# A change to a kernel

A Trainium2 kernel in raw Bass for eight cores. Each change is traced through the code before it is run; then its result is given, and at the end why.

## The inputs

From the reference program:

~~~python
D_MODEL = 1024
BATCH = 16
SEQ = 2048
DEPTH = 1
N_META = 16
POOL_WIDTH = 512
POOL_WINDOWS = (2, 4, 8, 16)
POOL_GROUP = POOL_WIDTH // len(POOL_WINDOWS)
HEAD_DIM = 64
N_HEADS = 8
N_KV_HEADS = 2
Q_PER_KV = N_HEADS // N_KV_HEADS
ATTN_WIDTH = N_HEADS * HEAD_DIM
KV_WIDTH = N_KV_HEADS * HEAD_DIM
WINDOW = 128
BLOCK = 128
ROT_DIM = HEAD_DIM // 4
ROPE_THETA = 500000.0
MIX_WIDTH = POOL_WIDTH + ATTN_WIDTH
IN_WIDTH = POOL_WIDTH + ATTN_WIDTH + 2 * KV_WIDTH
N_GROUPS = 4
EXPERTS_PER_GROUP = 4
N_EXPERTS = N_GROUPS * EXPERTS_PER_GROUP
TOP_K = 2
D_EXPERT = 256
EPS = 1e-6
NEG_INF = -1e30
kernel_name = "hymba_pool_swa_sink_hmoe"
def setup_inputs(seed: int = 0) -> dict:
    key = jax.random.key(seed)
    ks = jax.random.split(key, 20)
    f32 = jnp.float32
    n = lambda k, shape, s: jax.random.normal(k, shape, f32) * s
    return {
        "x": n(ks[0], (BATCH, SEQ, D_MODEL), 1.0),
        "meta_tokens": n(ks[1], (N_META, D_MODEL), 1.0),
        "attn_norm_gain": 1.0 + n(ks[2], (DEPTH, D_MODEL), 0.02),
        "w_in": n(ks[3], (DEPTH, D_MODEL, IN_WIDTH), D_MODEL ** -0.5),
        "w_pool": n(ks[4], (DEPTH, len(POOL_WINDOWS), POOL_GROUP, POOL_GROUP), POOL_GROUP ** -0.5),
        "pool_scale": 1.0 + n(ks[5], (DEPTH, POOL_WIDTH), 0.02),
        "q_norm_gain": 1.0 + n(ks[6], (DEPTH, HEAD_DIM), 0.02),
        "k_norm_gain": 1.0 + n(ks[7], (DEPTH, HEAD_DIM), 0.02),
        "attn_sinks": n(ks[8], (DEPTH, N_HEADS), 0.5),
        "w_out": n(ks[9], (DEPTH, MIX_WIDTH, D_MODEL), MIX_WIDTH ** -0.5),
        "ffn_norm_gain": 1.0 + n(ks[10], (DEPTH, D_MODEL), 0.02),
        "w_group_router": n(ks[11], (DEPTH, D_MODEL, N_GROUPS), D_MODEL ** -0.5),
        "w_expert_router": n(ks[12], (DEPTH, D_MODEL, N_EXPERTS), D_MODEL ** -0.5),
        "w_gate": n(ks[13], (DEPTH, N_EXPERTS, D_MODEL, D_EXPERT), D_MODEL ** -0.5),
        "w_up": n(ks[14], (DEPTH, N_EXPERTS, D_MODEL, D_EXPERT), D_MODEL ** -0.5),
        "w_down": n(ks[15], (DEPTH, N_EXPERTS, D_EXPERT, D_MODEL), D_EXPERT ** -0.5),
    }
~~~

## The kernel

This version passes the check below. Parts that the changes do not touch are left out, as marked.

~~~python
import math
import contextlib
import numpy as np
import concourse.bass as bass
import concourse.mybir as mybir
from concourse.bass_utils import run_bass_kernel_spmd
F32 = mybir.dt.float32
BF16 = mybir.dt.bfloat16
I32 = mybir.dt.int32
ALU = mybir.AluOpType
AF = mybir.ActivationFunctionType
AX = mybir.AxisListType
# ... lines 13 to 16 left out
NTT = NSEQ * SEQ // 128
TPS = SEQ // 128
NJ = 55
NC = 24
HROW = 1028
FAR = 8192.0
WROW = 8 * 512 + 2 * 1024
POOLW = (2, 4, 8, 16)
EPS = 1e-6
THETA = 500000.0
# ... lines 27 to 34 stand in the diff
    nc = bass.Bass("TRN2", target_bir_lowering=False)
    dr = {}
# ... lines 37 to 50 left out
    h1s = nc.dram_tensor("h1s", [NSEQ * SEQ, HROW], F32, kind="Internal").ap()
    wscr = nc.dram_tensor("wscr", [NE * 128, WROW], BF16, kind="Internal").ap()
    with contextlib.ExitStack() as st:
        def sb(name, shape, dt=F32):
            return st.enter_context(nc.sbuf_tensor(name, list(shape), dt))
        ident = sb("ident", [128, 128], BF16)
# ... lines 57 to 63 stand in the diff
        iota128 = sb("iota128", [128, 128], BF16)
# ... lines 65 to 70 stand in the diff
                    return s1.enter_context(nc.sbuf_tensor("p1_" + name, list(shape), dt))
                def sem(name):
                    return st.enter_context(nc.semaphore("p1_" + name))
                psum = s1.enter_context(nc.psum_tensor("p1_ps", [128, 4096], F32))
                def fb(b, lo, hi):
                    return psum[:, b * 512 + lo:b * 512 + hi]
# ... lines 77 to 99 left out
                LG = sb1("LG", [128, NTT, 20])
# ... lines 101 to 122 left out
                rD = [sb1("rD%d" % i, [128, 2, 4]) for i in range(2)]
                yt = [sb1("yt%d" % i, [128, 512], BF16) for i in range(2)]
# ... lines 125 to 135 stand in the diff
                l_stg = [sem("l_stg%d" % i) for i in range(4)]
# ... lines 137 to 143 stand in the diff
                    a_sin, a_esb, a_wpf, a_re = [
                        sem("a_" + n) for n in ("cast", "ss", "ln", "rs", "qk", "v", "u", "hl", "hs", "ed", "ep", "em",
                                                "sh", "lh", "rh", "sin", "esb", "wpf", "re")]
                d_id, d_trig, d_tab, d_negC, d_wr, d_wplT, d_wrr, d_wrm, d_mix, d_hr, d_qn, d_qkT, d_yT, d_md, d_mp, d_h1, \
                    d_rd, d_yt, d_lg, d_r, d_pro = [
                        sem("d_" + n) for n in ("id", "trig", "tab", "negC", "wr", "wplT", "wrr", "wrm", "mix", "hr", "qn", "qkT",
                                                "yT", "md", "mp", "h1", "rd", "yt", "lg", "r", "pro")]
                g_x0, g_pro, g_sq, g_rt, g_qfb, g_qfa = [sem("g_" + n) for n in ("x0", "pro", "sq", "rt", "qfb", "qfa")]
# ... lines 152 to 165 left out
                def sp(e):
                    e.dma_start(out=par[:], in_=dr["par"]).then_inc(l_par, 16)
                    for c in range(8):
                        if c >= 4:
                            e.wait_ge(a_cast, c - 3)
                        e.dma_start(out=wstg[:, c % 4, :], in_=dr["w_in"][c * 128:(c + 1) * 128, :]).then_inc(l_stg[c % 4], 16)
                        if c == 1:
                            e.dma_start(out=xt[0][:], in_=dr["xm"]).then_inc(l_xm, 16)
                        if c >= 4:
# ... lines 175 to 181 stand in the diff
                    for s in range(1, LAST + 2):
# ... lines 183 to 193 left out
                            gates(s // 8 - 2)
# ... lines 195 to 203 stand in the diff
                        if s == 2:
# ... lines 205 to 230 left out
                        if 0 <= tb < NTT:
                            first = tb % TPS == 0
# ... lines 233 to 259 left out
                        if a <= NTT:
# ... lines 261 to 264 left out
                                e.wait_ge(a_v, a)
# ... lines 266 to 271 stand in the diff
                                ins = e.matmul(fb(0, 0, 512), lhsT=xT[a % NXT][:, k, :], rhs=win[:, k, 512:1024], start=(k == 0), stop=(k == 7))
# ... lines 273 to 289 left out
                        if 0 <= tb < NTT:
# ... lines 291 to 295 left out
                            for g in range(2):
                                for b in range(4):
                                    o_ = fb(4 + g, b * 65, b * 65 + 65)
# ... lines 299 to 304 left out
                        if 0 <= tc < NTT:
# ... lines 306 to 313 left out
                            if a <= NTT:
# ... lines 315 to 320 stand in the diff
                                               start=(j == 0), stop=(j == 7))
# ... lines 322 to 331 left out
                        if a <= NTT:
# ... lines 333 to 335 left out
                                e.wait_ge(a_u, a)
# ... lines 337 to 342 stand in the diff
                            e.wait_ge(l_par, 16)
                        e.wait_ge(l_stg[c % 4], 16 * (c // 4 + 1))
                        e.activation(out=win[:, c, 0:1280], in_=wstg[:, c % 4, :], func=AF.Copy, scale=ag_t[:, c:c + 1]).then_inc(a_cast, 1)
                    def scale_x(n):
# ... lines 347 to 354 left out
                        e.activation(out=rs, in_=ss, func=AF.Ln, scale=1.0 / D, bias=eps_t[:]).then_inc(a_ln, 1)
                        e.wait_ge(a_ln, n + 1)
                        e.activation(out=rs, in_=rs, func=AF.Exp, scale=-0.5).then_inc(a_rs, 1)
# ... lines 358 to 360 left out
                    e.activation(out=sinT, in_=tA, func=AF.Sin, scale=2 * math.pi).then_inc(a_sin, 1)
                    e.wait_ge(d_trig, 2)
                    e.activation(out=cosT, in_=tA, func=AF.Sin, scale=2 * math.pi).then_inc(a_sin, 1)
# ... lines 364 to 368 left out
                    for s in range(0, LAST + 2):
# ... lines 370 to 385 left out
                        if a <= NTT:
# ... lines 387 to 391 left out
                            e.activation(out=qk[a % 2][:], in_=psum[:, 0:640], func=AF.Copy, scale=rs).then_inc(a_qk, 1)
# ... lines 393 to 399 left out
                            e.activation(out=vdst, in_=fb(1, 128, 256).rearrange("p (g d) -> p g d", g=2), func=AF.Copy, scale=rs).then_inc(a_v, 1)
                        if a + 1 <= NTT:
                            scale_x(a + 1)
                        if 0 <= th < NTT:
                            ss, rs, rsx = sth[th % 3][:, 0:1], sth[th % 3][:, 1:2], AUX[:, th, 0:1]
# ... lines 405 to 407 left out
                            e.activation(out=rs, in_=ss, func=AF.Ln, scale=1.0 / D, bias=eps_t[:]).then_inc(a_lh, 1)
# ... lines 409 to 411 left out
                            e.activation(out=rsx, in_=rs, func=AF.Exp, scale=-0.5).then_inc(a_rh, 1)
                        if a <= NTT:
                            e.wait_ge(d_hr, a + 1)
# ... lines 415 to 422 stand in the diff
                            else:
                                e.wait_ge(d_r, NROUTE * b + R_D21)
                                e.activation(out=RB[:, :, 55:56], in_=RB[:, :, 54:55], func=AF.Exp).then_inc(a_re, 1)
                        if a <= NTT:
# ... lines 427 to 430 left out
                            e.activation(out=ub[:], in_=fb(2, 0, 512), func=AF.Copy, scale=stx[a % 3][:, 1:2]).then_inc(a_u, 1)
                    e.wait_ge(d_r, NROUTE * 3 + R_GEXP)
                    e.activation(out=RB[:, :, 28:32], in_=RB[:, :, 28:32], func=AF.Exp).then_inc(a_re, 1)
                    e.wait_ge(d_r, NROUTE * 3 + R_D21)
                    e.activation(out=RB[:, :, 55:56], in_=RB[:, :, 54:55], func=AF.Exp).then_inc(a_re, 1)
                def dve(e):
                    npro = [0]
                    def chain(ins):
                        npro[0] += 1
                        ins.then_inc(d_pro, 1)
                        e.wait_ge(d_pro, npro[0])
# ... lines 442 to 488 left out
                    nr = [0]
                    def rop(ins):
                        ins.then_inc(d_r, 1)
                        nr[0] += 1
                    def route(b, part):
                        g0 = 8 * b
                        L = LG[:, g0:g0 + 8, :]
                        gl = L[:, :, 0:4]
                        el = L[:, :, 4:20].rearrange("p t (g e) -> p t g e", g=4)
                        b4, b44 = [128, 8, 4], [128, 8, 4, 4]
                        def c(lo, hi):
                            return RB[:, :, lo:hi]
                        gmax, gwm, gsum, gprob = c(20, 21), c(21, 22), c(22, 23), c(23, 24)
                        goh, gexp, tmp, ig = c(24, 28), c(28, 32), c(32, 48), c(48, 52)
                        m1, m2, d21, aa = c(52, 53), c(53, 54), c(54, 55), c(55, 56)
                        oh1, msk, oh2, den = c(56, 60), c(60, 64), c(64, 68), c(68, 69)
                        om1, om2, lt, ww, tt, uu = c(69, 70), c(70, 71), c(71, 72), c(72, 74), c(74, 76), c(76, 78)
# ... lines 506 to 511 stand in the diff
                            rop(e.tensor_tensor(out=oh, in0=oh, in1=first, op=ALU.mult))
                            e.wait_ge(d_r, nr[0])
                            rop(e.tensor_reduce(out=om, in_=oh, axis=AX.X, op=ALU.max))
                            e.wait_ge(d_r, nr[0])
# ... lines 516 to 537 stand in the diff
                            e.wait_ge(d_r, nr[0])
                            rop(e.tensor_reduce(out=m1, in_=ig, axis=AX.X, op=ALU.max))
                            e.wait_ge(d_r, nr[0])
                            rop(e.tensor_tensor(out=oh1, in0=ig, in1=m1.to_broadcast(b4), op=ALU.is_ge))
                        elif part == 3:
                            only_first(oh1, om1)
                            e.wait_ge(d_r, nr[0])
                            rop(e.scalar_tensor_tensor(out=msk, in0=oh1, scalar=-1e30, in1=ig, op0=ALU.mult, op1=ALU.add))
                        elif part == 4:
                            e.wait_ge(d_r, nr[0])
                            rop(e.tensor_reduce(out=m2, in_=msk, axis=AX.X, op=ALU.max))
# ... lines 549 to 559 stand in the diff
                            e.wait_ge(d_r, nr[0])
                            rop(e.tensor_tensor(out=w1, in0=den, in1=gprob, op=ALU.mult))
                            e.wait_ge(d_r, nr[0])
                            rop(e.tensor_tensor(out=w2, in0=w1, in1=aa, op=ALU.mult))
                            e.wait_ge(d_r, nr[0])
                            rop(e.tensor_tensor(out=tt, in0=ww, in1=lt.to_broadcast([128, 8, 2]), op=ALU.mult))
                            e.wait_ge(d_r, nr[0])
                            rop(e.tensor_tensor(out=uu, in0=ww, in1=tt, op=ALU.subtract))
                            e.wait_ge(d_r, nr[0])
                            rop(e.tensor_tensor(out=AUX[:, g0:g0 + 8, 1:2], in0=c(74, 75), in1=c(77, 78), op=ALU.add))
                            rop(e.tensor_tensor(out=AUX[:, g0:g0 + 8, 2:3], in0=c(75, 76), in1=c(76, 77), op=ALU.add))
                        elif part == 6:
                            rop(e.tensor_tensor(out=mm, in0=oh1, in1=oh2, op=ALU.add))
                            e.wait_ge(d_r, nr[0])
                            for i, (one, two) in enumerate(((c(78, 79), c(79, 81)), (c(79, 80), c(80, 82)), (c(81, 82), RB[:, :, 78:82:2]))):
                                rop(e.tensor_tensor(out=p6[:, :, 2 * i:2 * i + 2], in0=one.to_broadcast([128, 8, 2]), in1=two, op=ALU.mult))
                            e.wait_ge(d_r, nr[0])
                            rop(e.tensor_tensor(out=A24[:, g0:g0 + 8, :].rearrange("p t (g c) -> p t g c", g=4),
                                                in0=goh.unsqueeze(3).to_broadcast([128, 8, 4, 6]),
                                                in1=p6.unsqueeze(2).to_broadcast([128, 8, 4, 6]), op=ALU.mult))
                        elif part == 7:
                            if b == 0:
                                e.wait_ge(g_pro, G_TAB)
# ... lines 583 to 588 stand in the diff
                            e.wait_ge(p_fold, 1)
                            e.tensor_tensor(out=wplT[:].rearrange("p (g c) -> p g c", g=4), in0=hb(4, 0, 512).rearrange("p (g c) -> p g c", g=4),
                                            in1=ps_t.unsqueeze(2).to_broadcast([128, 4, 128]), op=ALU.mult).then_inc(d_wplT, 1)
# ... lines 592 to 595 left out
                        if 0 <= tb < NTT:
# ... lines 597 to 602 left out
                            e.tensor_tensor(out=PT3, in0=PT3, in1=mask_d[:].unsqueeze(1).to_broadcast([128, 8, 128]), op=ALU.mult).then_inc(d_md, 1)
                            if tb % TPS:
                                e.wait_ge(a_ep, nprev(tb))
                                PT3 = PTp[tb % 2].rearrange("p (h t) -> p h t", h=8)
                                e.tensor_tensor(out=PT3, in0=PT3, in1=mask_p[:].unsqueeze(1).to_broadcast([128, 8, 128]), op=ALU.mult).then_inc(d_mp, 1)
# ... lines 608 to 615 left out
                        if 0 <= tb < NTT:
# ... lines 617 to 625 left out
                            e.reciprocal(out=rD[tb % 2][:], in_=rD[tb % 2][:]).then_inc(d_rd, 1)
                            e.wait_ge(d_rd, 2 * tb + 2)
                            e.tensor_tensor(out=yt[tb % 2][:].rearrange("p (b g d) -> p g b d", b=4, g=2), in0=ph[:, :, :, 0:64],
                                            in1=rD[tb % 2][:].unsqueeze(3).to_broadcast([128, 2, 4, 64]), op=ALU.mult).then_inc(d_yt, 1)
                        if 0 <= tc < NTT:
# ... lines 631 to 634 left out
                            e.tensor_tensor(out=h1t[tc % NH][:], in0=psum[:, 3072:4096], in1=xt[(tc + 1) % NX][:], op=ALU.add).then_inc(d_h1, 1)
# ... lines 636 to 648 left out
                        if 0 <= tc < NTT:
# ... lines 650 to 655 stand in the diff
                                e.wait_ge(g_qfb, a - 1)
                                e.wait_ge(g_rt, 3 * (a - 1))
                            e.tensor_tensor(out=qn[a % 2][:], in0=qk[a % 2][:].rearrange("p (h d) -> p h d", h=10),
                                            in1=hs[a % 2][:].unsqueeze(2).to_broadcast([128, 10, 64]), op=ALU.mult).then_inc(d_qn, 1)
# ... lines 660 to 667 stand in the diff
                    ng = [0]
                    def step(ins):
# ... lines 670 to 765 left out
        def moe():
            with contextlib.ExitStack() as s1:
                def sb1(name, shape, dt=F32):
                    return s1.enter_context(nc.sbuf_tensor("moe_" + name, list(shape), dt))
                def sem(name):
                    return st.enter_context(nc.semaphore("moe_" + name))
                psum = s1.enter_context(nc.psum_tensor("moe_ps", [128, 4096], F32))
                def fb(b, lo, hi):
                    return psum[:, b * 512 + lo:b * 512 + hi]
                def hb(b, lo, hi):
                    return psum[:, b * 512:(b + 1) * 512].bitcast(BF16)[:, lo:hi]
                NROW = 6
                wpl = [[sb1("wpl%d%d" % (r, x), [128, WROW], BF16) for x in range(2)] for r in range(3)]
                hrow = [sb1("hrow%d" % i, [128, HROW]) for i in range(NROW)]
                mb = [sb1("mb%d" % i, [128, 1024], BF16) for i in range(2)]
                mT = [sb1("mT%d" % i, [128, 8, 128], BF16) for i in range(3)]
                sg = [sb1("sg%d" % i, [128, 256]) for i in range(2)]
# ... lines 783 to 832 stand in the diff
                        e.indirect_dma_start(out=hrow[j % NROW][:, :], out_offset=None, in_=h1s,
                                             in_offset=bass.IndirectOffsetOnAxis(ap=tok[:, turn_of[j]:turn_of[j] + 1], axis=0),
                                             bounds_check=last_row, oob_is_err=False).then_inc(l_row[j % NROW], 16)
                    def scatter(j):
                        e.wait_ge(d_add, j + 1)
                        e.indirect_dma_start(out=out, out_offset=bass.IndirectOffsetOnAxis(ap=tok[:, turn_of[j]:turn_of[j] + 1], axis=0),
                                             in_=ybuf[j % 3][:, :], in_offset=None,
                                             bounds_check=last_row, oob_is_err=False).then_inc(o_y[j % 3], 16)
                    def weights(j):
                        if j >= 3:
                            e.wait_ge(p_dn, 2 * (j - 2))
                        t = turn_of[j]
                        for x in range(2):
# ... lines 846 to 856 stand in the diff
                        if j >= 1:
# ... lines 858 to 860 left out
                        if j + NROW - 1 < NJ:
                            gather(j + NROW - 1)
                    scatter(NJ - 1)
# ... lines 864 to 889 stand in the diff
                            e.wait_ge(d_mb, j + 1)
# ... lines 891 to 947 left out
                def act(e):
# ... lines 949 to 953 left out
                    def turned(j, x):
                        e.wait_ge(p_th, 2 * j + x + 1)
# ... lines 956 to 961 stand in the diff
                        if j < NJ:
                            silu(j, 0)
# ... lines 964 to 1022 stand in the diff
                    e.tensor_copy(out=tok[:], in_=tokf[:]).then_inc(d_tok, 1)
                    def norm(j):
                        e.wait_ge(l_row[j % NROW], 16 * (j // NROW + 1))
# ... lines 1026 to 1028 left out
                        e.scalar_tensor_tensor(out=mb[j % 2][:], in0=h[:, 0:1024], scalar=h[:, 1024:1025], in1=fgb[:],
                                               op0=ALU.mult, op1=ALU.mult).then_inc(d_mb, 1)
# ... lines 1031 to 1035 left out
                    def hidden(j, x):
# ... lines 1037 to 1039 left out
                        e.scalar_tensor_tensor(out=hid[x][:], in0=sg[x][:], scalar=hrow[j % NROW][:, 1025 + x:1026 + x], in1=fb(2 + x, 256, 512),
                                               op0=ALU.mult, op1=ALU.mult).then_inc(d_hid, 1)
                    def add(j):
# ... lines 1043 to 1132 left out
    return np.concatenate(outs, axis=0)
~~~

## The check

Each version is built for the chip and then run in the instruction-level simulator with its race detector on. The run must end, and the outputs must be finite and agree with the reference within bounds. A version can fail by a data race, a semaphore race, a deadlock, NaN or inf, wrong values, a read of memory that it has not written, or a refusal by the build. The simulator fills memory that was never written with NaN and refuses most reads of bytes that still belong to an earlier tile.

## Change 1, to the kernel above

~~~diff
--- before.py
+++ after.py
@@ -27,8 +27,10 @@
 INV_FREQ = [1.0 / (THETA ** (i / 8.0)) for i in range(8)]
 LAST = NTT + 3
 NX, NXT, NH = 7, 4, 3
-NROUTE = 45
-R_GEXP, R_D21, R_GATES = 4, 20, 32
+NROUTE = 46
+KPLACE = 6
+R_GEXP, R_D21, R_GATES = 8, 19, 33
+R_LAST_A24, R_LAST_GATES = 3 * 46 + 27, 3 * 46 + 38
 def nprev(t):
     return t - t // TPS
 def build_nc():
@@ -57,7 +59,7 @@
         tri = sb("tri", [128, 128], BF16)
         ones128 = sb("ones128", [128, 128], BF16)
         A24 = sb("A24", [128, NTT, NC], BF16)
-        Acum = sb("Acum", [128, NTT + 1, NC], BF16)
+        Acum = sb("Acum", [128, NTT - 7, NC], BF16)
         AUX = sb("AUX", [128, NTT, 4])
         fgb = sb("fgb", [128, 1024])
         iota55 = sb("iota55", [128, NJ])
@@ -65,6 +67,13 @@
         i128 = sb("i128", [128, NTT])
         pcol = sb("pcol", [128, 1])
         steps = sb("steps", [128, 2, NC], BF16)
+        spare = sb("spare", [128, 5120])
+        lo1 = spare[:].bitcast(BF16)[:, 0:4096].rearrange("p (i q) -> p i q", i=NTT)
+        hi0 = sb("hi0", [128, NTT])
+        baseb = sb("baseb", [128, NC], BF16)
+        widx = sb("widx", [128, 2, NJ], I32)
+        run_first = (0, 19, 37)
+        o_aux = st.enter_context(nc.semaphore("o_aux"))
         def phase1():
             with contextlib.ExitStack() as s1:
                 def sb1(name, shape, dt=F32):
@@ -125,11 +134,25 @@
                 yT = [sb1("yT%d" % i, [128, 512], BF16) for i in range(2)]
                 mixT = [sb1("mixT%d" % i, [128, 512], BF16) for i in range(2)]
                 h1t = [sb1("h1t%d" % i, [128, 1024]) for i in range(NH)]
-                wstg = sb1("wstg", [128, 4, 1280])
+                wstg = spare[:].rearrange("p (a b) -> p a b", a=4)
+                small = sb1("small", [128, 8])
+                smalli = sb1("smalli", [128, 1], I32)
+                dcol = sb1("dcol", [128, 2])
+                ntb = sb1("ntb", [128, 1], BF16)
+                ntri = sb1("ntri", [128, NC], BF16)
+                cls = sb1("cls", [128, 2 * NJ], BF16)
+                exf = sb1("exf", [128, 2, NJ])
+                same = sb1("same", [128, 2, NJ])
+                wif = sb1("wif", [128, 2, NJ])
+                rk = sb1("rk", [128, 8, NC])
+                rank8 = sb1("rank8", [128, 8])
+                hif8 = sb1("hif8", [128, 8])
+                hii8 = sb1("hii8", [128, 8], I32)
+                lo8 = sb1("lo8", [128, 8])
                 posi = sb1("posi", [128, 17], I32)
                 posf = sb1("posf", [128, 17])
                 wo1 = PT
-                woT = wstg[:].rearrange("p a b -> p (a b)").bitcast(BF16)[:, 0:8192].rearrange("p (k c) -> p k c", k=8)
+                woT = spare[:].bitcast(BF16)[:, 0:8192].rearrange("p (k c) -> p k c", k=8)
                 ag_t, fgc, ps_t = par[:, 0:8], par[:, 8:16], par[:, 16:20]
                 wrs = par[:, 20:180].rearrange("p (k n) -> p k n", k=8)
                 l_xm, l_par, l_fg, l_wp, l_wo1, l_wo2, l_woT = [sem("l_" + n) for n in ("xm", "par", "fg", "wp", "wo1", "wo2", "woT")]
@@ -137,7 +160,10 @@
                 l_x = [sem("l_x%d" % i) for i in range(NX)]
                 l_xT = [sem("l_xT%d" % i) for i in range(NXT)]
                 o_h = [sem("o_h%d" % i) for i in range(NH)]
-                o_w, o_aux = sem("o_w"), sem("o_aux")
+                o_w = sem("o_w")
+                p_step, p_cnt, p_rank, p_base, p_cls = [sem("p_" + n) for n in ("step", "cnt", "rank", "base", "cls")]
+                d_c, d_cls, d_rk, d_lo = [sem("d_" + n) for n in ("c", "cls", "rk", "lo")]
+                (C_DCOL, C_CNT, C_INT, C_FLT, C_NTB, C_NTRI, C_START) = range(1, 8)
                 p_q, p_u, p_tqk, p_sd, p_sp, p_sm, p_pl, p_pv, p_ty, p_wo, p_rt, p_fold = [
                     sem("p_" + n) for n in ("q", "u", "tqk", "sd", "sp", "sm", "pl", "pv", "ty", "wo", "rt", "fold")]
                 a_cast, a_ss, a_ln, a_rs, a_qk, a_v, a_u, a_hl, a_hs, a_ed, a_ep, a_em, a_sh, a_lh, a_rh, \
@@ -175,7 +201,7 @@
                             e.dma_start(out=xt[c - 3][:], in_=dr["x"][(c - 4) * 128:(c - 3) * 128, :]).then_inc(l_x[c - 3], 16)
                     e.dma_start(out=fgb[:], in_=dr["fg"].partition_broadcast(128)).then_inc(l_fg, 16)
                     def gates(b):
-                        e.wait_ge(d_r, NROUTE * b + R_GATES)
+                        e.wait_ge(d_r, NROUTE * b + R_GATES if b < 3 else R_LAST_GATES)
                         with nc.allow_non_contiguous_dma(reason="four numbers of a row"):
                             e.dma_start(out=h1s[b * 1024:(b + 1) * 1024, 1024:1028].rearrange("(t p) c -> p t c", p=128),
                                         in_=AUX[:, 8 * b:8 * b + 8, :]).then_inc(o_aux, 16)
@@ -195,9 +221,17 @@
                     gates(3)
                     for i in range(NH):
                         e.wait_ge(o_h[i], 16 * ((NTT - i + NH - 1) // NH))
-                    e.wait_ge(o_aux, 16 * 4)
                     e.wait_ge(l_fg, 16)
                 def pe(e):
+                    def rank(b):
+                        for i in range(8 * b, 8 * b + 8):
+                            o_ = fb(0 if b == 3 else 1, 280 + i % 8 * NC, 280 + (i % 8 + 1) * NC)
+                            e.matmul(o_, lhsT=tri[:], rhs=A24[:, i, :], start=True, stop=False)
+                            if b == 3:
+                                for n in range(24, i):
+                                    e.matmul(o_, lhsT=ones128[:], rhs=A24[:, n, :], start=False, stop=False)
+                            ins = e.matmul(o_, lhsT=ones128[:], rhs=Acum[:, min(i, 24), :], start=False, stop=True)
+                        ins.then_inc(p_rank, 1)
                     e.wait_ge(d_id, 1)
                     for s in range(0, LAST + 1):
                         a, tb, tc = s, s - 3, s - 4
@@ -266,6 +300,8 @@
                             e.wait_ge(l_xT[a % NXT], 16 * (a // NXT + 1))
                             if tc >= 1:
                                 e.wait_ge(d_lg, tc)
+                            if s in (21, 29):
+                                e.wait_ge(d_rk, KPLACE * (s // 8 - 2) + 1)
                             for k in range(8):
                                 e.matmul(fb(1, 0, 276), lhsT=xT[a % NXT][:, k, :], rhs=win[:, k, 1024:1300], start=(k == 0), stop=(k == 7))
                             for k in range(8):
@@ -315,6 +351,9 @@
                                 e.wait_ge(a_v, a + 1)
                             elif tc >= 1:
                                 e.wait_ge(d_lg, tc)
+                            if s in (20, 28):
+                                e.wait_ge(d_r, NROUTE * (s // 8 - 1))
+                                rank(s // 8 - 2)
                             for j in range(8):
                                 src = mixT if j < 4 else yT
                                 ins = e.matmul(fb(1, 480, 500), lhsT=src[tc % 2][:, j % 4 * 128:(j % 4 + 1) * 128], rhs=wrm[:, j, :],
@@ -337,6 +376,24 @@
                             for k in range(8):
                                 ins = e.matmul(fb(2, 0, 512), lhsT=xT[a % NXT][:, k, :], rhs=win[:, k, 0:512], start=(k == 0), stop=(k == 7))
                             ins.then_inc(p_u, 1)
+                    for t in range(2):
+                        ins = e.matmul(fb(4, t, t + 1)[0:NC, :], lhsT=steps[:, t, :], rhs=ones128[:, 0:1], start=True, stop=True)
+                    ins.then_inc(p_step, 1)
+                    e.wait_ge(d_r, NROUTE * 3)
+                    e.wait_ge(d_lo, 2)
+                    e.wait_ge(d_lg, NTT)
+                    rank(2)
+                    e.wait_ge(d_r, R_LAST_A24)
+                    e.matmul(fb(5, 0, 1)[0:NC, :], lhsT=Acum[:, 24, :], rhs=ones128[:, 0:1], start=True, stop=False)
+                    for i in range(24, NTT):
+                        ins = e.matmul(fb(5, 0, 1)[0:NC, :], lhsT=A24[:, i, :], rhs=ones128[:, 0:1], start=False, stop=(i == NTT - 1))
+                    ins.then_inc(p_cnt, 1)
+                    rank(3)
+                    e.wait_ge(d_c, C_NTRI)
+                    e.matmul(fb(2, 0, NC), lhsT=ones128[0:NC, :], rhs=ntri[0:NC, :], start=True, stop=True).then_inc(p_base, 1)
+                    e.matmul(fb(2, 32, 33)[0:NC, :], lhsT=tri[0:NC, 0:NC], rhs=ntb[0:NC, :], start=True, stop=True).then_inc(p_base, 1)
+                    e.wait_ge(d_cls, 1)
+                    e.matmul(fb(6, 0, 2 * NJ), lhsT=ones128[0:NC, :], rhs=cls[0:NC, :], start=True, stop=True).then_inc(p_cls, 1)
                 def act(e):
                     def wcast(c):
                         if c == 0:
@@ -415,8 +472,8 @@
                             e.activation(out=hs[a % 2][:], in_=hs[a % 2][:], func=AF.Ln, scale=1.0 / 64, bias=eps_t[:]).then_inc(a_hl, 1)
                             e.wait_ge(a_hl, a + 1)
                             e.activation(out=hs[a % 2][:], in_=hs[a % 2][:], func=AF.Exp, scale=-0.5).then_inc(a_hs, 1)
-                        if s >= 13 and s % 8 in (5, 1):
-                            b, second = divmod(s - 13, 8)
+                        if s >= 14 and s % 8 in (6, 1):
+                            b, second = divmod(s - 14, 8)
                             if not second:
                                 e.wait_ge(d_r, NROUTE * b + R_GEXP)
                                 e.activation(out=RB[:, :, 28:32], in_=RB[:, :, 28:32], func=AF.Exp).then_inc(a_re, 1)
@@ -506,6 +563,7 @@
                         mm, p6 = c(78, 82), c(82, 88)
                         w1, w2 = c(72, 73), c(73, 74)
                         tmp4 = tmp.rearrange("p t (g e) -> p t g e", g=4)
+                        rsx = AUX[:, g0:g0 + 8, 0:1]
                         first = wt4[:].unsqueeze(1).to_broadcast(b4)
                         def only_first(oh, om):
                             e.wait_ge(d_r, nr[0])
@@ -516,22 +574,18 @@
                             rop(e.tensor_tensor(out=oh, in0=oh, in1=om.to_broadcast(b4), op=ALU.is_equal))
                         if part == 0:
                             e.wait_ge(d_lg, g0 + 8)
-                            e.wait_ge(a_rh, g0 + 8)
                             if b:
                                 e.wait_ge(d_r, nr[0])
-                            rop(e.tensor_tensor(out=L, in0=L, in1=AUX[:, g0:g0 + 8, 0:1].to_broadcast([128, 8, 20]), op=ALU.mult))
-                            e.wait_ge(d_r, nr[0])
                             rop(e.tensor_reduce(out=gmax, in_=gl, axis=AX.X, op=ALU.max))
                             e.wait_ge(d_r, nr[0])
                             rop(e.tensor_tensor(out=goh, in0=gl, in1=gmax.to_broadcast(b4), op=ALU.is_ge))
                             rop(e.tensor_tensor(out=gexp, in0=gl, in1=gmax.to_broadcast(b4), op=ALU.subtract))
                         elif part == 1:
                             only_first(goh, gwm)
-                            e.wait_ge(a_re, 2 * b + 1)
-                            rop(e.tensor_reduce(out=gsum, in_=gexp, axis=AX.X, op=ALU.add))
-                            e.wait_ge(d_r, nr[0])
-                            rop(e.reciprocal(out=gprob, in_=gsum))
+                            e.wait_ge(d_r, nr[0])
                             rop(e.tensor_tensor(out=tmp4, in0=el, in1=goh.unsqueeze(3).to_broadcast(b44), op=ALU.mult))
+                            e.wait_ge(a_rh, g0 + 8)
+                            rop(e.tensor_tensor(out=gexp, in0=gexp, in1=rsx.to_broadcast(b4), op=ALU.mult))
                         elif part == 2:
                             e.wait_ge(d_r, nr[0])
                             rop(e.tensor_reduce(out=ig, in_=tmp.rearrange("p t (g e) -> p t e g", g=4), axis=AX.X, op=ALU.add))
@@ -549,11 +603,16 @@
                             e.wait_ge(d_r, nr[0])
                             rop(e.tensor_tensor(out=oh2, in0=msk, in1=m2.to_broadcast(b4), op=ALU.is_ge))
                             rop(e.tensor_tensor(out=d21, in0=m2, in1=m1, op=ALU.subtract))
+                            e.wait_ge(d_r, nr[0])
+                            rop(e.tensor_tensor(out=d21, in0=d21, in1=rsx, op=ALU.mult))
                             only_first(oh2, om2)
                         elif part == 5:
+                            e.wait_ge(a_re, 2 * b + 2)
                             e.wait_ge(d_r, nr[0])
                             rop(e.tensor_tensor(out=lt, in0=om1, in1=om2, op=ALU.is_gt))
-                            e.wait_ge(a_re, 2 * b + 2)
+                            rop(e.tensor_reduce(out=gsum, in_=gexp, axis=AX.X, op=ALU.add))
+                            e.wait_ge(d_r, nr[0])
+                            rop(e.reciprocal(out=gprob, in_=gsum))
                             rop(e.tensor_scalar(out=den, in0=aa, scalar1=1.0, scalar2=None, op0=ALU.add))
                             e.wait_ge(d_r, nr[0])
                             rop(e.reciprocal(out=den, in_=den))
@@ -583,6 +642,25 @@
                             for i in range(g0, g0 + 8):
                                 e.wait_ge(d_r, nr[0])
                                 rop(e.tensor_tensor(out=Acum[:, i + 1, :], in0=Acum[:, i, :], in1=A24[:, i, :], op=ALU.add))
+                    nk = [0]
+                    def kop(ins):
+                        nk[0] += 1
+                        ins.then_inc(d_rk, 1)
+                        e.wait_ge(d_rk, nk[0])
+                    def ranks(b):
+                        g0 = 8 * b
+                        e.wait_ge(p_rank, b + 1)
+                        kop(e.tensor_tensor(out=rk[:], in0=fb(0 if b == 3 else 1, 280, 472).rearrange("p (i c) -> p i c", c=NC),
+                                            in1=A24[:, g0:g0 + 8, :], op=ALU.mult))
+                    def places(b):
+                        g0 = 8 * b
+                        kop(e.tensor_reduce(out=rank8[:], in_=rk[:], axis=AX.X, op=ALU.add))
+                        kop(e.tensor_scalar(out=hif8[:], in0=rank8[:], scalar1=1.0 / 128, scalar2=-0.498, op0=ALU.mult, op1=ALU.add))
+                        kop(e.tensor_copy(out=hii8[:], in_=hif8[:]))
+                        kop(e.tensor_copy(out=hi0[:, g0:g0 + 8], in_=hii8[:]))
+                        kop(e.scalar_tensor_tensor(out=lo8[:], in0=hi0[:, g0:g0 + 8], scalar=-128.0, in1=rank8[:], op0=ALU.mult, op1=ALU.add))
+                        e.tensor_tensor(out=lo1[:, g0:g0 + 8, :], in0=iota128[:].unsqueeze(1).to_broadcast([128, 8, 128]),
+                                        in1=lo8[:].unsqueeze(2).to_broadcast([128, 8, 128]), op=ALU.is_equal).then_inc(d_lo, 1)
                     for s in range(0, LAST + 1):
                         a, tb, tc = s, s - 3, s - 4
                         if s == 2:
@@ -650,6 +728,8 @@
                             e.wait_ge(p_rt, tc + 1)
                             e.wait_ge(a_v, tc + 2)
                             e.tensor_tensor(out=LG[:, tc, :], in0=fb(1, 480, 500), in1=LG[:, tc, :], op=ALU.add).then_inc(d_lg, 1)
+                            if s in (20, 28):
+                                ranks(s // 8 - 2)
                         if a <= NTT:
                             e.wait_ge(a_hs, a + 1)
                             if a >= 2:
@@ -660,8 +740,50 @@
                         if s >= 12:
                             b, part = divmod(s - 12, 8)
                             route(b, part)
-                    for part in range(8):
+                        if s in (20, 28):
+                            places(s // 8 - 2)
+                    for part in (0, 1, 2, 3, 4, 6):
                         route(3, part)
+                    def chain2(ins, val):
+                        ins.then_inc(d_c, 1)
+                        e.wait_ge(d_c, val)
+                    e.wait_ge(p_step, 1)
+                    chain2(e.tensor_copy(out=dcol[0:NC, :], in_=fb(4, 0, 2)[0:NC, :]), C_DCOL)
+                    sm = [small[0:NC, i:i + 1] for i in range(4)]
+                    e.wait_ge(p_cnt, 1)
+                    chain2(e.tensor_scalar(out=sm[0], in0=fb(5, 0, 1)[0:NC, :], scalar1=1.0 / 128, scalar2=127.0 / 128 - 0.499,
+                                           op0=ALU.mult, op1=ALU.add), C_CNT)
+                    chain2(e.tensor_copy(out=smalli[0:NC, :], in_=sm[0]), C_INT)
+                    chain2(e.tensor_copy(out=sm[2], in_=smalli[0:NC, :]), C_FLT)
+                    chain2(e.tensor_copy(out=ntb[0:NC, :], in_=sm[2]), C_NTB)
+                    chain2(e.tensor_scalar(out=ntri[0:NC, :], in0=tri[0:NC, 0:NC], scalar1=sm[2], scalar2=None, op0=ALU.mult), C_NTRI)
+                    ranks(2)
+                    places(2)
+                    e.wait_ge(p_base, 2)
+                    chain2(e.tensor_copy(out=sm[3], in_=fb(2, 32, 33)[0:NC, :]), C_START)
+                    for t in range(2):
+                        ins = e.tensor_scalar(out=cls[0:NC, t * NJ:(t + 1) * NJ], in0=iota55[0:NC, :], scalar1=sm[3],
+                                              scalar2=dcol[0:NC, t:t + 1], op0=ALU.is_ge, op1=ALU.mult)
+                    ins.then_inc(d_cls, 1)
+                    e.tensor_copy(out=baseb[:], in_=fb(2, 0, NC))
+                    route(3, 5)
+                    n = [C_START]
+                    def then(ins):
+                        n[0] += 1
+                        ins.then_inc(d_c, 1)
+                        e.wait_ge(d_c, n[0])
+                    e.wait_ge(p_cls, 1)
+                    then(e.tensor_copy(out=exf[:].rearrange("p x t -> p (x t)"), in_=fb(6, 0, 2 * NJ)))
+                    then(e.tensor_tensor(out=same[:, :, 1:NJ], in0=exf[:, :, 1:NJ], in1=exf[:, :, 0:NJ - 1], op=ALU.is_equal))
+                    for t in run_first:
+                        ins = e.memset(same[:, :, t:t + 1], 0.0)
+                    then(ins)
+                    then(e.tensor_scalar(out=wif[:], in0=exf[:], scalar1=128.0, scalar2=pcol[:], op0=ALU.mult, op1=ALU.add))
+                    then(e.tensor_scalar(out=same[:], in0=same[:], scalar1=FAR, scalar2=-1.0, op0=ALU.mult, op1=ALU.add))
+                    then(e.tensor_tensor(out=wif[:], in0=wif[:], in1=same[:], op=ALU.add))
+                    e.tensor_copy(out=widx[:], in_=wif[:])
+                    ranks(3)
+                    places(3)
                 def pool(e):
                     def made(ins):
                         ins.then_inc(g_pro, 1)
@@ -783,50 +905,27 @@
                 hid = [sb1("hid%d" % i, [128, 256], BF16) for i in range(2)]
                 hidT = [sb1("hidT%d" % i, [128, 256], BF16) for i in range(2)]
                 ybuf = [sb1("ybuf%d" % i, [128, 1024]) for i in range(3)]
-                small = sb1("small", [128, 8])
-                smalli = sb1("smalli", [128, 1], I32)
-                dcol = sb1("dcol", [128, 2])
-                ntb = sb1("ntb", [128, 1], BF16)
-                ntri = sb1("ntri", [128, NC], BF16)
-                base = sb1("base", [128, NC])
-                cls = sb1("cls", [128, 2 * NJ], BF16)
-                slotm = sb1("slotm", [128, NTT, NC])
-                slot = sb1("slot", [128, NTT])
+                slotm = sb1("slotm", [128, NTT, NC], BF16)
                 hif = sb1("hif", [128, NTT])
-                hii = sb1("hii", [128, NTT], I32)
-                lo = sb1("lo", [128, NTT])
                 hi1 = sb1("hi1", [128, NTT, NJ], BF16)
                 hiA = sb1("hiA", [128, NTT, NJ], BF16)
                 hiB = sb1("hiB", [128, NTT, NJ], BF16)
-                lo1 = sb1("lo1", [128, NTT, 128], BF16)
-                exf = sb1("exf", [128, 2, NJ])
-                same = sb1("same", [128, 2, NJ])
-                wif = sb1("wif", [128, 2, NJ])
-                widx = sb1("widx", [128, 2, NJ], I32)
                 tokf = sb1("tokf", [128, NJ])
                 tokp = sb1("tokp", [128, NJ])
                 tok = sb1("tok", [128, NJ], I32)
                 l_w = [[sem("l_w%d%d" % (r, x)) for x in range(2)] for r in range(3)]
                 l_row = [sem("l_row%d" % i) for i in range(NROW)]
                 o_y = [sem("o_y%d" % i) for i in range(3)]
-                g_zero, d_c, d_cls, d_widx, d_lo, d_hi, d_tok = [
-                    sem(n) for n in ("g_zero", "d_c", "d_cls", "d_widx", "d_lo", "d_hi", "d_tok")]
-                p_step, p_cnt, p_rank, p_base, p_cls, p_tok = [sem("p_" + n) for n in ("step", "cnt", "rank", "base", "cls", "tok")]
+                a_zero, d_hi1, d_hi, a_hi, d_c, d_tok, p_tok = [sem(n) for n in ("a_zero", "d_hi1", "d_hi", "a_hi", "d_c", "d_tok", "p_tok")]
                 p_t, p_gu, p_th, p_dn = [sem("p_" + n) for n in ("t", "gu", "th", "dn")]
                 a_sg, a_hT = sem("a_sg"), sem("a_hT")
                 d_mb, d_mT, d_hid, d_add = sem("d_mb"), sem("d_mT"), sem("d_hid"), sem("d_add")
-                (C_DCOL, C_CNT, C_INT, C_FLT, C_NTB, C_NTRI, C_START) = range(1, 8)
-                first = (0, 19, 37, NJ)
-                turn_of = [first[i % 3] + i // 3 for i in range(NJ)]
+                turn_of = [run_first[i % 3] + i // 3 for i in range(NJ)]
                 def pool(e):
                     bounds = [e.alloc_register("last%d" % i) for i in range(2)]
                     e.reg_mov(bounds[0], NSEQ * SEQ - 1)
                     e.reg_mov(bounds[1], NE * 128 - 1)
                     last_row, last_weight = [e.snap(r, donate=True) for r in bounds]
-                    for i in range(NROW):
-                        ins = e.memset(hrow[i][:], 0.0)
-                    ins.then_inc(g_zero, 1)
-                    e.wait_ge(g_zero, 1)
                     def gather(j):
                         if j >= NROW:
                             e.wait_ge(d_add, j - NROW + 1)
@@ -846,11 +945,14 @@
                             e.indirect_dma_start(out=wpl[j % 3][x][:, :], out_offset=None, in_=wscr,
                                                  in_offset=bass.IndirectOffsetOnAxis(ap=widx[:, x, t:t + 1], axis=0),
                                                  bounds_check=last_weight, oob_is_err=False).then_inc(l_w[j % 3][x], 16)
-                    e.wait_ge(d_widx, 1)
                     weights(0)
+                    e.wait_ge(o_aux, 16 * 4)
+                    e.wait_ge(a_zero, 1)
+                    e.wait_ge(d_tok, 1)
+                    for j in range(3):
+                        gather(j)
                     weights(1)
-                    e.wait_ge(d_tok, 1)
-                    for j in range(NROW - 1):
+                    for j in range(3, NROW - 1):
                         gather(j)
                     weights(2)
                     for j in range(NJ):
@@ -864,26 +966,13 @@
                     for i in range(3):
                         e.wait_ge(o_y[i], 16 * ((NJ - i + 2) // 3))
                 def pe(e):
-                    for t in range(2):
-                        ins = e.matmul(fb(7, t, t + 1)[0:NC, :], lhsT=steps[:, t, :], rhs=ones128[:, 0:1], start=True, stop=True)
-                    ins.then_inc(p_step, 1)
-                    e.matmul(fb(2, 0, 1)[0:NC, :], lhsT=Acum[:, NTT, :], rhs=ones128[:, 0:1], start=True, stop=True).then_inc(p_cnt, 1)
-                    for i in range(NTT):
-                        o_ = fb(i // 16, i % 16 * NC, (i % 16 + 1) * NC)
-                        e.matmul(o_, lhsT=tri[:], rhs=A24[:, i, :], start=True, stop=False)
-                        ins = e.matmul(o_, lhsT=ones128[:], rhs=Acum[:, i, :], start=False, stop=True)
-                    ins.then_inc(p_rank, 1)
-                    e.wait_ge(d_c, C_NTRI)
-                    e.matmul(fb(3, 0, NC), lhsT=ones128[0:NC, :], rhs=ntri[0:NC, :], start=True, stop=True).then_inc(p_base, 1)
-                    e.matmul(fb(4, 0, 1)[0:NC, :], lhsT=tri[0:NC, 0:NC], rhs=ntb[0:NC, :], start=True, stop=True).then_inc(p_base, 1)
-                    e.wait_ge(d_cls, 1)
-                    e.matmul(fb(6, 0, 2 * NJ), lhsT=ones128[0:NC, :], rhs=cls[0:NC, :], start=True, stop=True).then_inc(p_cls, 1)
-                    e.wait_ge(d_hi, 2)
-                    for i in range(NTT):
-                        if i % 8 == 0:
-                            e.wait_ge(d_lo, i // 8 + 1)
-                        e.matmul(fb(5, 0, NJ), lhsT=lo1[:, i, :], rhs=hiA[:, i, :], start=(i == 0), stop=False)
-                        ins = e.matmul(fb(5, 0, NJ), lhsT=lo1[:, i, :], rhs=hiB[:, i, :], start=False, stop=(i == NTT - 1))
+                    for n in range(2):
+                        if n == 0:
+                            e.wait_ge(d_hi, 1)
+                        else:
+                            e.wait_ge(a_hi, 1)
+                        for i in range(NTT):
+                            ins = e.matmul(fb(5, 0, NJ), lhsT=lo1[:, i, :], rhs=(hiA, hiB)[n][:, i, :], start=(n == 0 and i == 0), stop=(n == 1 and i == NTT - 1))
                     ins.then_inc(p_tok, 1)
                     def flip(j, k):
                         if k == 0:
@@ -956,6 +1045,11 @@
                         if j >= 1:
                             e.wait_ge(p_dn, 2 * j)
                         e.activation(out=hidT[x][:], in_=hb(4 + x, 0, 256), func=AF.Copy).then_inc(a_hT, 1)
+                    for i in range(NROW):
+                        ins = e.activation(out=hrow[i][:], in_=pcol[:].to_broadcast([128, HROW]), func=AF.Copy, scale=0.0)
+                    ins.then_inc(a_zero, 1)
+                    e.wait_ge(d_hi1, 1)
+                    e.activation(out=hiB[:], in_=hi1[:], func=AF.Copy, scale=pcol[:]).then_inc(a_hi, 1)
                     for j in range(NJ + 1):
                         if j >= 1:
                             turned(j - 1, 1)
@@ -964,59 +1058,18 @@
                             turned(j, 0)
                             silu(j, 1)
                 def dve(e):
-                    def chain(ins, val):
-                        ins.then_inc(d_c, 1)
-                        e.wait_ge(d_c, val)
-                    e.wait_ge(p_step, 1)
-                    chain(e.tensor_copy(out=dcol[0:NC, :], in_=fb(7, 0, 2)[0:NC, :]), C_DCOL)
-                    sm = [small[0:NC, i:i + 1] for i in range(4)]
-                    e.wait_ge(p_cnt, 1)
-                    chain(e.tensor_scalar(out=sm[0], in0=fb(2, 0, 1)[0:NC, :], scalar1=1.0 / 128, scalar2=127.0 / 128 - 0.499,
-                                          op0=ALU.mult, op1=ALU.add), C_CNT)
-                    chain(e.tensor_copy(out=smalli[0:NC, :], in_=sm[0]), C_INT)
-                    chain(e.tensor_copy(out=sm[2], in_=smalli[0:NC, :]), C_FLT)
-                    chain(e.tensor_copy(out=ntb[0:NC, :], in_=sm[2]), C_NTB)
-                    chain(e.tensor_scalar(out=ntri[0:NC, :], in0=tri[0:NC, 0:NC], scalar1=sm[2], scalar2=None, op0=ALU.mult), C_NTRI)
-                    e.wait_ge(p_base, 2)
-                    n = [C_START]
+                    n = [0]
                     def then(ins):
                         n[0] += 1
                         ins.then_inc(d_c, 1)
                         e.wait_ge(d_c, n[0])
-                    e.tensor_copy(out=sm[3], in_=fb(4, 0, 1)[0:NC, :]).then_inc(d_c, 1)
-                    e.wait_ge(d_c, C_START)
-                    for t in range(2):
-                        ins = e.tensor_scalar(out=cls[0:NC, t * NJ:(t + 1) * NJ], in0=iota55[0:NC, :], scalar1=sm[3],
-                                              scalar2=dcol[0:NC, t:t + 1], op0=ALU.is_ge, op1=ALU.mult)
-                    ins.then_inc(d_cls, 1)
-                    then(e.tensor_scalar(out=base[:], in0=fb(3, 0, NC), scalar1=128.0, scalar2=None, op0=ALU.mult))
-                    e.wait_ge(p_cls, 1)
-                    then(e.tensor_copy(out=exf[:].rearrange("p x t -> p (x t)"), in_=fb(6, 0, 2 * NJ)))
-                    then(e.tensor_tensor(out=same[:, :, 1:NJ], in0=exf[:, :, 1:NJ], in1=exf[:, :, 0:NJ - 1], op=ALU.is_equal))
-                    for r in range(3):
-                        ins = e.memset(same[:, :, first[r]:first[r] + 1], 0.0)
-                    then(ins)
-                    then(e.tensor_scalar(out=wif[:], in0=exf[:], scalar1=128.0, scalar2=pcol[:], op0=ALU.mult, op1=ALU.add))
-                    then(e.tensor_scalar(out=same[:], in0=same[:], scalar1=FAR, scalar2=-1.0, op0=ALU.mult, op1=ALU.add))
-                    then(e.tensor_tensor(out=wif[:], in0=wif[:], in1=same[:], op=ALU.add))
-                    e.tensor_copy(out=widx[:], in_=wif[:]).then_inc(d_widx, 1)
-                    e.wait_ge(p_rank, 1)
-                    then(e.tensor_tensor(out=slotm[:].rearrange("p (h i) c -> p h i c", h=2),
-                                         in0=psum[:, 0:1024].rearrange("p (h x) -> p h x", h=2)[:, :, 0:16 * NC].rearrange("p h (i c) -> p h i c", c=NC),
-                                         in1=base[:].unsqueeze(1).unsqueeze(1).to_broadcast([128, 2, 16, NC]), op=ALU.add))
-                    then(e.tensor_tensor(out=slotm[:], in0=slotm[:], in1=A24[:], op=ALU.mult))
-                    then(e.tensor_reduce(out=slot[:], in_=slotm[:], axis=AX.X, op=ALU.add))
-                    then(e.tensor_scalar(out=hif[:], in0=slot[:], scalar1=1.0 / 128, scalar2=-0.498, op0=ALU.mult, op1=ALU.add))
-                    then(e.tensor_copy(out=hii[:], in_=hif[:]))
-                    then(e.tensor_copy(out=hif[:], in_=hii[:]))
-                    then(e.scalar_tensor_tensor(out=lo[:], in0=hif[:], scalar=-128.0, in1=slot[:], op0=ALU.mult, op1=ALU.add))
-                    then(e.tensor_tensor(out=hi1[:], in0=iota55[:].unsqueeze(1).to_broadcast([128, NTT, NJ]),
-                                         in1=hif[:].unsqueeze(2).to_broadcast([128, NTT, NJ]), op=ALU.is_equal))
+                    then(e.tensor_tensor(out=slotm[:], in0=A24[:], in1=baseb[:].unsqueeze(1).to_broadcast([128, NTT, NC]), op=ALU.mult))
+                    then(e.tensor_reduce(out=hif[:], in_=slotm[:], axis=AX.X, op=ALU.add))
+                    then(e.tensor_tensor(out=hif[:], in0=hif[:], in1=hi0[:], op=ALU.add))
+                    e.tensor_tensor(out=hi1[:], in0=iota55[:].unsqueeze(1).to_broadcast([128, NTT, NJ]),
+                                    in1=hif[:].unsqueeze(2).to_broadcast([128, NTT, NJ]), op=ALU.is_equal).then_inc(d_hi1, 1)
+                    e.wait_ge(d_hi1, 1)
                     e.tensor_tensor(out=hiA[:], in0=hi1[:], in1=i128[:].unsqueeze(2).to_broadcast([128, NTT, NJ]), op=ALU.mult).then_inc(d_hi, 1)
-                    e.tensor_scalar(out=hiB[:], in0=hi1[:], scalar1=pcol[:], scalar2=None, op0=ALU.mult).then_inc(d_hi, 1)
-                    for q in range(4):
-                        e.tensor_tensor(out=lo1[:, 8 * q:8 * q + 8, :], in0=iota128[:].unsqueeze(1).to_broadcast([128, 8, 128]),
-                                        in1=lo[:, 8 * q:8 * q + 8].unsqueeze(2).to_broadcast([128, 8, 128]), op=ALU.is_equal).then_inc(d_lo, 1)
                     e.wait_ge(p_tok, 1)
                     then(e.tensor_scalar(out=tokp[:], in0=fb(5, 0, NJ), scalar1=0.0, scalar2=FAR, op0=ALU.is_equal, op1=ALU.mult))
                     then(e.scalar_tensor_tensor(out=tokf[:], in0=fb(5, 0, NJ), scalar=-1.0, in1=tokp[:], op0=ALU.add, op1=ALU.add))
~~~

### Trace

1. The hunks in order.
 - Constants: `NROUTE = 46`, `KPLACE = 6`, `R_GEXP, R_D21, R_GATES = 8, 19, 33`, `R_LAST_A24 = 138 + 27`, `R_LAST_GATES = 138 + 38`.
 - Outer buffers: `Acum` cut to 25 slots; new `spare` (with the `lo1` view), `hi0`, `baseb`, `widx`, `run_first`, `o_aux`.
 - Phase 1 buffers: `wstg` and `woT` become views of `spare`; `small`, `ntri`, `cls` and others move in, `rk`, `lo8` and others are new; new semaphores `p_rank`, `d_rk`, `d_lo`, `d_c` and others.
 - SP: `gates(3)` waits for `R_LAST_GATES`; the `o_aux` wait leaves.
 - PE: `rank(b)` at s=20 and s=28, a `d_rk` wait at s=21 and s=29, and a tail using banks 0, 1, 2, 4, 5, 6.
 - ACT: the exp points move to s%8 in (6, 1).
 - `route`: the `L` scaling is dropped, `gexp` and `d21` are scaled instead, `gsum`/`gprob` move to part 5.
 - DVE: `ranks`, `places`, and a tail with parts in the order (0, 1, 2, 3, 4, 6), then 5.
 - `moe`: tables removed, `hrow` zeroed on ACT, `hiB` made on ACT, token matmuls in two passes.

2. Do the `d_r` constants hold? Part 0 has 3 ops. Part 1 has `only_first` (3), `tmp4` and the scaled `gexp`, reaching 8 = `R_GEXP`. Part 2 adds 3 (11). Part 3 adds 4 (15). Part 4: m2 16, oh2 17, d21 18, scaled d21 19 = `R_D21`, `only_first` 22. Part 5: lt 23, gsum 24, gprob 25, den 26 and 27, w1 28, w2 29, tt 30, uu 31, AUX 32 and 33 = `R_GATES`. Part 6: mm, three p6, A24, giving 38. Part 7: 8, giving 46. In block 3 without part 5, part 6 ends at 22 + 5 = 27, and part 5 then reaches 38. All constants agree.

3. Is the exp timing circular? ACT at s=14 waits for 8, which DVE issues at s=13. At s=17 it waits for 19, issued at s=16, and DVE's part 5 at s=17 waits for `a_re` 2. Blocks 1 and 2 fall at s=22, 25 and 30, 33; block 3 follows the ACT loop with 146 and 157, and part 5 waits for 8. `gsum` reads `gexp` only after `a_re`, and there is no cycle.

4. Are the values kept? rs is an exponential, hence positive, so argmax on unscaled logits is unchanged, and the softmax inputs are the differences times `rsx`. The wait `e.wait_ge(a_rh, g0 + 8)` precedes the first read of `rsx`. This closes.

5. Does `Acum` with 25 slots overflow? The loop reaches s=35, so block 2 part 7 writes `Acum[:, 24, :]` last; block 3 skips part 7. `rank(3)` uses `Acum[:, min(i, 24), :]` and adds `A24[:, n, :]` for n from 24. The count also starts from slot 24. This closes.

6. Can `rank` collide in bank 1? At s=20 PE waits for `NROUTE` and writes columns 280 to 471, then the router matmuls to column 480. DVE's `ranks(0)` stands after the LG add, which waits for `p_rt`, so PE is done with the bank. At s=21 PE waits for `d_rk` 1 before writing bank 1; at s=29 for 7, as six kops make a block. `rank(2)` waits for `d_lg` NTT and `d_lo` 2. This closes.

7. The reordering in the DVE tail: `for part in (0, 1, 2, 3, 4, 6): route(3, part)`. What separates part 4 from part 6? Part 4 ends with `only_first(oh2, om2)`, whose last line is `rop(e.tensor_tensor(out=oh, in0=oh, in1=om.to_broadcast(b4), op=ALU.is_equal))`. `rop` only increments `d_r` and counts; it does not wait. The next line printed in `route` is `if part == 0:`, so the helper ends there.

8. Part 6 opens with `rop(e.tensor_tensor(out=mm, in0=oh1, in1=oh2, op=ALU.add))`, and only after it comes `e.wait_ge(d_r, nr[0])`. In block 3 the previous DVE instruction is therefore op 22, which writes `oh2` = RB columns 64 to 67, and op 23 reads those columns with no wait. The last wait passed, inside `only_first`, was for 138 + 21; the write makes 138 + 22.

9. Was this so before? Parts 5 and 6 then ran in turn, and part 5 begins with `e.wait_ge(d_r, nr[0])` before `lt`, covering the `oh2` write. Blocks 0 to 2 keep that order. Only block 3 loses it, because part 5 was moved behind part 6.

10. Does the DVE queue order cover it? The Trainium skill's page "VectorE: DVE Perf Modes" says that the drain does not make a same-engine read-after-write safe: with no semaphore between two consecutive ops, the reader was measured reading stale data. FIFO issue is not completion. No wait from another engine lies between: the list loop calls `route` twice in succession. So the access is unordered.

11. Other neighbours in that list: part 1 opens through `only_first` with a wait; parts 2 and 4 open with a wait; part 3 through `only_first`. Part 5 after 6 waits for `a_re` and `d_r`. Only the step from 4 to 6 is bare.

12. Tail chains: `chain2` runs `d_c` through 1 to 7 and `then` carries on from 7. PE waits for `C_NTRI` = 6 before the base matmuls; DVE waits for `p_base` 2, writes `cls`, and PE answers in bank 6. `p_cnt` waits for 165, which part 6 issues before DVE waits on it. No deadlock appears. Count, base and rank use banks 5, 2 and 0 or 1, and DVE reads each after its semaphore.

13. Operands: the PSUM reads on DVE have one PSUM input each; `pcol[:].to_broadcast([128, HROW])` is a plain broadcast source; `hif` and `rank8` reduce into fp32. Nothing here is refused. The SBUF total cannot be formed, since many allocations are left out.

14. `moe`: gathers wait for `o_aux` 64, `a_zero` 1 and `d_tok` 1. The second token pass waits for `a_hi`, and `hiA` and `hi1` have their semaphores. `lo1` and `widx` cross the phase boundary without a semaphore; the lines joining the phases are left out, so nothing is concluded there.

15. Forecast: the one certain fault is the read of `oh2` by the `mm` add directly behind the `is_equal` that writes it, in block 3 only. It is present on every schedule, as the two instructions are adjacent on DVE. The race detector should stop there, before any output is compared.

Verdict before the run: it fails with a data race (chance of passing: 4 in 100).

### Result

The version failed with a data race.

~~~text
RaceCondition: Single-core race (core 0)
READ(p1_RB) without proper synchronization with prior op WRITE(p1_RB) which is DVE instruction #623, but this READ is only synchronized with DVE instructions through #622.
Prior Instruction I-6745 : DVE TensorTensor out=[dt.float32@p1_RB_set+64:[[768, 128], [96, 8], [1, 4]]] in=[dt.float32@p1_RB_set+64:[[768, 128], [96, 8], [1, 4]], dt.float32@p1_RB_set+70:[[768, 128], [96, 8], [0, 4]]] op=AluOpType.is_equal  update:S[p1_d_r]++1
Current Instruction I-6746 : DVE TensorTensor out=[dt.float32@p1_RB_set+78:[[768, 128], [96, 8], [1, 4]]] in=[dt.float32@p1_RB_set+56:[[768, 128], [96, 8], [1, 4]], dt.float32@p1_RB_set+64:[[768, 128], [96, 8], [1, 4]]] op=AluOpType.add  update:S[p1_d_r]++1
~~~

## Trying a fix

Steps 7 to 10 found this fault: instruction I-6745 is the closing `is_equal` on `oh2` (`RB+64`, DVE #623), and I-6746 is the `mm` add of part 6 reading it, synchronized only through #622. Part 6 must wait for its own inputs.

~~~diff
--- before.py
+++ after.py
@@ -629,4 +629,5 @@
                             rop(e.tensor_tensor(out=AUX[:, g0:g0 + 8, 2:3], in0=c(75, 76), in1=c(76, 77), op=ALU.add))
                         elif part == 6:
+                            e.wait_ge(d_r, nr[0])
                             rop(e.tensor_tensor(out=mm, in0=oh1, in1=oh2, op=ALU.add))
                             e.wait_ge(d_r, nr[0])
~~~

The added wait asks for every `rop` issued so far, 138 + 22 in block 3, so the write of `oh2` has completed before `mm` reads it. It adds no increment, hence all `d_r` constants stand, and it waits only on earlier DVE instructions, so it cannot deadlock. The other printed route parts open with a wait where they need one. The remaining risk is a later fault in the tail or across the phase boundary that this race hid. Chance of passing: 82 in 100.

The patched version passed the check.

The patched version passed, so the added wait cures the race and no later fault showed in the simulator; it was not run on a chip. The whole change stands. In blocks 0 to 2 the wait also covers the two `AUX` writes that end part 5, which part 6 does not read.

## Why change 1 failed

The rule is the one in the Trainium skill's page "VectorE: DVE Perf Modes": the drain after each DVE op does not make a same-engine read after write safe, so the reader needs a wait that counts the write, or an explicit drain. Before the change, the wait that opens part 5, ahead of `lt`, protected part 6 in every block. A chip could read the tail of `oh2` stale and so build a wrong `A24`; not run.

The trace in hindsight. The forecast of the trace was right, and steps 7 to 10 decided it. The recount gives 22 ops through part 4, 27 after part 6 and 38 after part 5 in block 3, as step 2 has it.

Step 11 holds too: parts 1 to 5 all wait before their first dependent read, so among the calls of the block 3 list only the step from 4 to 6 was bare.

The patched version settles, for the simulator, the doubt that step 14 left on `lo1` and `widx` crossing the phases.

To carry over. When a change reorders or skips parts of a chain on one engine, check at each new seam that every read in the next part is ordered behind the writes it takes its data from, wherever in the chain those writes now stand. In a chain on DVE like this one, a write whose bytes the next part neither reads nor overwrites needs no wait there.
